# Transformer stack with mixed attention, gated feed-forward layers and routed experts

A Trainium2 kernel in Tile, and a series of changes to it. Each change is traced through the code, then its result is given.

The kernel carries 256 tokens of width 1024 in the resident tile `h` through two blocks of two layers each. Every weight unit is loaded into a `raw` tile by sync-queue DMAs and split by the scalar and vector engines into `hi` and `lo` parts, and `mm3` adds three matmul products per call into PSUM. The routed layer gathers up to 128 tokens per expert with one-hot `place` matrices, runs eight experts two to a gather, and adds their outputs back into `h` through `back`; tokens beyond 128 go through `overflow` inside a conditional block. Tagged pools with fixed slot counts recycle the working buffers, and the framework derives every semaphore wait from the tile accesses. `issue_after` edges additionally place some vector splits behind chosen vector instructions.

## The inputs

The reference program's inputs, by name, type and shape:

~~~text
x: float32 [1, 256, 1024]
mem: float32 [1, 256, 1024]
emb_ln_g: float32 [1024]
emb_ln_b: float32 [1024]
w_in: float32 [2, 1024, 5024]
na_rpb: float32 [2, 4, 15, 31]
gqa_q_norm: float32 [2, 64]
gqa_k_norm: float32 [2, 64]
mla_q_norm: float32 [2, 256]
mla_kv_norm: float32 [2, 128]
mla_w_uq: float32 [2, 256, 384]
mla_w_ukv: float32 [2, 128, 512]
w_proj_a: float32 [2, 256, 1024]
w_proj_b: float32 [2, 512, 1024]
w_proj_c: float32 [2, 256, 1024]
w_out: float32 [2, 1024, 1024]
mem_wq: float32 [2, 1024, 1024]
mem_wkv: float32 [2, 1024, 2048]
mem_wo: float32 [2, 1024, 1024]
ln_g: float32 [2, 3, 1024]
ln_b: float32 [2, 3, 1024]
ffn_w_gu: float32 [1, 1024, 5632]
ffn_w_down: float32 [1, 2816, 1024]
moe_router: float32 [1, 1024, 8]
moe_w_gu: float32 [1, 8, 1024, 5632]
moe_w_down: float32 [1, 8, 2816, 1024]
positions_2: int32 [1, 256]
norm_g_2: float32 [2, 3, 1024]
w_in_2: float32 [2, 1024, 6344]
qk_norm_g_2: float32 [2, 6, 64]
lambda_params_2: float32 [2, 4, 64]
diff_subln_g_2: float32 [2, 128]
w_branch_2: float32 [2, 1024, 1024]
w_out_2: float32 [2, 1024, 1024]
ffn_w_gate_2: float32 [2, 2, 1024, 2816]
ffn_w_up_2: float32 [2, 2, 1024, 2816]
ffn_w_down_2: float32 [2, 2, 2816, 1024]
~~~

## The kernel

This version passes the check below. Parts that the changes do not touch are left out, as marked.

~~~python
import math
from contextlib import ExitStack, nullcontext
import numpy as np
import concourse.bass as bass
import concourse.tile as tile
from concourse import mybir
from concourse.masks import make_identity
from concourse._compat import with_exitstack
F32 = mybir.dt.float32
F32R = mybir.dt.float32r
BF16 = mybir.dt.bfloat16
I32 = mybir.dt.int32
AF = mybir.ActivationFunctionType
ALU = mybir.AluOpType
AX = mybir.AxisListType
PSUM = bass.MemoryType.PSUM
P = 128
D = 1024
S = 256
KC = D // P
DEPTH = 2
DFF = 2816
FC = DFF // P
NEXP = 8
ALPHA = (2 * DEPTH) ** 0.25
LN_EPS = 1e-5
RMS_EPS = 1e-6
NEG = -1.0e30
GONE = -3.0e38
SLOTS = 128
RAW_BUFS = 7
SPLIT_BUFS = 8
TAIL = 8
AHEAD = 4
LEAD = 30
LEAD_1 = 30
LEAD_2 = 30
T_FROM = 512
NEXT_SPLIT = 8
NEXT_RAW = 7
QB = 3
# ... lines 42 to 49 left out
FF_CHUNKS = [(i, min(i + 512, DFF)) for i in range(0, DFF, 512)]
TWO_PI_PARTS_BITS = 12
def _split_const(value, bits, parts):
    out = []
    rest = value
    for _ in range(parts):
        m, e = math.frexp(rest)
        part = math.ldexp(round(math.ldexp(m, bits)), e - bits)
        out.append(part)
        rest -= part
    return out
class _Net:
    def __init__(self, ctx, tc, d, out):
        self.tc, self.nc, self.d, self.out = tc, tc.nc, d, out
        pool = lambda n, b, **k: ctx.enter_context(tc.tile_pool(name=n, bufs=b, **k))
        self.wp = pool("wp", SPLIT_BUFS)
        self.tp = pool("tp", 2)
        self.cp = pool("cp", 1)
        self.gp = pool("gp", 2)
        self.pp = pool("pp", 5)
        self.qp = pool("qp", QB)
        self.sp = pool("sp", 32)
        self.bp = pool("bp", 2)
        self.pmm = pool("pmm", 4, space=PSUM)
        self.psS = pool("psS", 2, space=PSUM)
        self.psT = pool("psT", 2, space=PSUM)
        self.flip = 0
        self.early = []
        self.chain, self.ahead, self.lead = [], 0, LEAD
        c, nc = self.cp, self.nc
        self.h = c.tile([P, 2, D], F32, name="h")
        self.ident = c.tile([P, P], F32, name="ident")
        make_identity(nc, self.ident)
        self.identb = c.tile([P, P], BF16, name="identb")
        nc.vector.tensor_copy(self.identb, self.ident)
    def const(self, name, shape, src):
        t = self.cp.tile([P] + list(shape), F32, name=name)
        self.nc.sync.dma_start(t, src)
        return t
    def load_consts(self):
# ... lines 90 to 96 left out
        self.causb = c.tile([P, P], BF16, name="causb")
        nc.vector.tensor_copy(self.causb, self.causal)
    def small(self, n=16, dt=F32):
        return self.sp.tile([P, 16], dt, tag="sm", name="sm")[:, :n]
    def ptile(self):
        return self.pp.tile([P, 640], F32, tag="p", name="p")
    def qtile(self):
        return self.qp.tile([P, 512], F32, tag="q", name="q")
    def mm(self):
        return self.pmm.tile([P, 512], F32, tag="mm", name="mm")
    def ps_s(self):
        return self.psS.tile([P, 512], F32, tag="S", name="pS")
    def ps_t(self):
        return self.psT.tile([P, 512], F32, tag="T", name="pT")
    def new_x(self):
        return (self.tp.tile([P, KC, S], F32R, tag="Th", name="Th"),
                self.tp.tile([P, KC, S], F32R, tag="Tl", name="Tl"))
    def big(self, dt=F32):
        return (self.cp.tile([P, 6144], dt, tag="G", name="G"), self.cp.tile([P, 5952], dt, tag="Z", name="Z"))
    def copy(self, out, in_):
        self.flip ^= 1
        if self.flip:
            self.nc.scalar.copy(out, in_)
        else:
            self.nc.vector.tensor_copy(out, in_)
    def unit(self, *pieces):
        n = sum(p.shape[2] for p in pieces)
        cuts = [sum(q.shape[2] for q in pieces[:i]) for i in range(len(pieces))]
        return self.split_unit(pieces[0].shape[1], n,
                               [(slice(None), slice(o, o + p.shape[2]), p) for o, p in zip(cuts, pieces)])
    def unit_rows(self, pieces):
        a = sum(p.shape[1] for p in pieces)
        cuts = [sum(q.shape[1] for q in pieces[:i]) for i in range(len(pieces))]
        return self.split_unit(a, pieces[0].shape[2],
                               [(slice(o, o + p.shape[1]), slice(None), p) for o, p in zip(cuts, pieces)])
    def split_unit(self, a, n, pieces):
        if self.early:
            shape, raw, parts = self.early.pop(0)
            assert shape == (a, n)
            return parts or self.split_raw(a, n, raw)
        return self.split_raw(a, n, self.load_raw(a, n, pieces))
    def load_raw(self, a, n, pieces):
        raw = self.wp.tile([P, a, n], F32, tag="raw", name="raw", bufs=RAW_BUFS)
        for rows, cols, src in pieces:
            self.nc.sync.dma_start(raw[:, rows, cols], src)
        return raw
    def split_raw(self, a, n, raw):
        nc = self.nc
        hi = self.wp.tile([P, a, n], F32R, tag="hi", name="hi")
        lo = self.wp.tile([P, a, n], F32R, tag="lo", name="lo")
        with self.tc.high_priority(offset=self.lead) if self.lead else nullcontext():
            nc.scalar.copy(hi, raw)
            with self.behind_chain():
                nc.vector.tensor_sub(lo, raw, hi.bitcast(F32))
        return hi, lo
    def behind_chain(self):
        if not self.chain:
            return nullcontext()
        self.ahead += 1
        return self.tc.issue_after(self.chain[0 if self.ahead <= AHEAD else -1][1])
    def mm3(self, ps, a, b, first, last):
        mm = self.nc.tensor.matmul
        mm(ps, a[0], b[0], start=first, stop=False)
        mm(ps, a[0], b[1], start=False, stop=False)
        mm(ps, a[1], b[0], start=False, stop=last)
    def proj(self, X, W, pieces, evac, toks=2):
        n = sum(b - a for a, b in pieces)
        per = 2 if n > 256 else 4
        units = [self.unit(*[W[k * P:(k + per) * P, a:b].rearrange("(k p) n -> p k n", p=P) for a, b in pieces])
                 for k in range(0, KC, per)]
        for t in range(toks):
            ps = self.mm()[:, :n]
            for k in range(KC):
                u = units[k // per]
                self.mm3(ps, (X[0][:, k, t * P:(t + 1) * P], X[1][:, k, t * P:(t + 1) * P]),
                         (u[0][:, k % per], u[1][:, k % per]), k == 0, k == KC - 1)
            evac(t, ps)
    def proj_t(self, X, W, c0, evac):
        us = [self.unit(W[k * P:(k + 4) * P, c0:c0 + 256].rearrange("(k p) n -> p k n", p=P)) for k in (0, 4)]
        ps = self.mm().rearrange("p (j s) -> p j s", j=2)
        for j in range(2):
            for k in range(KC):
                u, kk = us[k // 4], k % 4
                self.mm3(ps[:, j], (u[0][:, kk, j * P:(j + 1) * P], u[1][:, kk, j * P:(j + 1) * P]),
                         (X[0][:, k], X[1][:, k]), k == 0, k == KC - 1)
        evac(ps)
    def proj_acc(self, lhs, W, kc, fin):
        tail = min(TAIL, kc)
        self.chain, self.ahead = [], 0
        acc = [[self.ps_s(), self.ps_s()], None]
        acc[1] = [self.mm(), self.mm()]
        def step(u, k, t):
            a = lhs(k, t)
            for half in range(2):
                cs = slice(half * 512, (half + 1) * 512)
                self.mm3(acc[t][half], a, (u[0][:, 0, cs], u[1][:, 0, cs]), k == 0, k == kc - 1)
        def get(k):
            return self.unit(W[k * P:(k + 1) * P].rearrange("(k p) n -> p k n", p=P))
# ... lines 195 to 203 left out
    def split_out(self, ps, hi, lo, scale=None):
        nc = self.nc
        if scale is None:
            a = nc.scalar.copy(hi, ps)
            b = nc.vector.tensor_sub(lo, ps, hi.bitcast(F32))
        else:
            a = nc.scalar.activation(hi, ps, AF.Copy, scale=scale)
            b = nc.vector.scalar_tensor_tensor(lo, ps, scale, hi.bitcast(F32), ALU.mult, ALU.subtract)
        return a.ins, b.ins
    def transpose_split(self, srcs, hi, lo, scale=None):
        ps = self.ps_t()
        n = len(srcs)
        for j, s in enumerate(srcs):
            self.nc.tensor.transpose(ps[:, j * P:(j + 1) * P], s, self.ident)
        return self.split_out(ps[:, :n * P].rearrange("p (n s) -> p n s", n=n), hi, lo, scale)
    def to_x(self, src, t, X, scale=None):
        for g in range(2):
            sl = (slice(None), slice(4 * g, 4 * g + 4), slice(t * P, (t + 1) * P))
            last = self.transpose_split([src[:, (4 * g + j) * P:(4 * g + j + 1) * P] for j in range(4)],
                                        X[0][sl], X[1][sl], scale)
        return last
    def rsqrt(self, v, n):
# ... lines 226 to 230 left out
        for _ in range(3):
            if n == 1:
                nc.vector.scalar_tensor_tensor(t, y, m, y, ALU.mult, ALU.mult)
            else:
                nc.vector.tensor_mul(t, y, y)
                nc.vector.tensor_mul(t, t, m)
            nc.vector.scalar_tensor_tensor(y, t, 1.5, y, ALU.add, ALU.mult)
        return y
    def bcast_row(self, src):
        t = self.gp.tile([P, D], F32, tag="gb", name="gb")
        self.nc.sync.dma_start(t, src.partition_broadcast(P))
        return t
    def layer_norm(self, halves, dst, g, b, sums):
# ... lines 244 to 257 left out
    def post_norm(self, g, b, X):
        nc = self.nc
        def fin(t, acc):
            x = self.h[:, t]
            parts, sums = [], self.small(2)
            for i in range(2):
                s = slice(i * 512, (i + 1) * 512)
                parts.append(self.ptile()[:, :512])
                nc.vector.scalar_tensor_tensor(parts[i], x[:, s], ALPHA, acc[i], ALU.mult, ALU.add,
                                               accum_out=sums[:, i:i + 1])
            self.layer_norm(parts, x, g, b, sums)
            self.chain.append(self.to_x(x, t, X))
        return fin
    def rms_to_x(self, t, g, X):
        nc = self.nc
        x = self.h[:, t]
        ss, v = self.small(2), self.small(1)
        for i in range(2):
            nc.scalar.activation(self.ptile()[:, :512], x[:, i * 512:(i + 1) * 512], AF.Square,
                                 scale=1.0 / 32.0, accum_out=ss[:, i:i + 1])
        nc.vector.scalar_tensor_tensor(v, ss[:, 0:1], RMS_EPS, ss[:, 1:2], ALU.add, ALU.add)
        r = self.rsqrt(v, 1)
        for i in range(2):
            xn = self.ptile()[:, :512]
            s = slice(i * 512, (i + 1) * 512)
            nc.vector.scalar_tensor_tensor(xn, x[:, s], r, g[:, s], ALU.mult, ALU.mult)
            sl = (slice(None), slice(4 * i, 4 * i + 4), slice(t * P, (t + 1) * P))
            last = self.transpose_split([xn[:, j * P:(j + 1) * P] for j in range(4)], X[0][sl], X[1][sl])
        self.chain.append(last)
    def add_and_rms(self, factor, g, X):
        nc = self.nc
        def fin(t, acc):
            x = self.h[:, t]
            for i in range(2):
                s = slice(i * 512, (i + 1) * 512)
                nc.vector.scalar_tensor_tensor(x[:, s], acc[i], factor, x[:, s], ALU.mult, ALU.add)
            if g is not None:
                self.rms_to_x(t, g, X)
            else:
                nc.sync.dma_start(self.out[0, t * P:(t + 1) * P], x)
        return fin
    def softmax_head(self, src, dst, off, causal):
        nc = self.nc
        nm, sm, rc = self.small(2), self.small(2), self.small(2)
        if not causal:
            nc.vector.tensor_reduce(nm, src.rearrange("p (t k) -> p t k", t=2), AX.X, ALU.max, negate=True)
        else:
            for t in range(2):
                nc.vector.tensor_reduce(nm[:, t:t + 1], src[:, off[t]:off[t + 1]], AX.X, ALU.max, negate=True)
        for t in range(2):
            s = slice(off[t], off[t + 1])
            nc.scalar.activation(dst[:, s], src[:, s], AF.Exp, bias=nm[:, t:t + 1], accum_out=sm[:, t:t + 1])
        nc.vector.reciprocal(rc, sm)
        return rc
    def divide(self, dst, rc, off):
        for t in range(2):
            s = slice(off[t], off[t + 1])
            self.nc.gpsimd.tensor_scalar(dst[:, s], dst[:, s], rc[:, t:t + 1], 1.0, ALU.mult, ALU.mult)
    def probs_t(self, prob, causal):
        nc = self.nc
        ps = self.ps_t()
        if causal:
            blocks = [(0, 0), (0, 1), (1, 1)]
            src = [0, P, 2 * P]
        else:
            blocks = [(0, 0), (0, 1), (1, 0), (1, 1)]
            src = [0, 2 * P, P, 3 * P]
# ... lines 325 to 330 left out
    def pv(self, yps, pt, v, causal):
        mm = self.nc.tensor.matmul
        mm(yps, v(0), pt[:, 0:S], start=True, stop=False)
        if causal:
            mm(yps[:, P:S], v(1), pt[:, S:S + P], start=False, stop=True)
        else:
            mm(yps, v(1), pt[:, S:2 * S], start=False, stop=True)
    def interleave(self, starts, fillers, first=0):
        fillers = list(fillers)
        for f in fillers[:first]:
            f()
        fillers = fillers[first:]
        done, finish = 0, None
        for i, s in enumerate(starts):
# ... lines 345 to 353 left out
    def attend_pair(self, heads, Y, chunk, causal, bias=None, add=None):
        nc = self.nc
        off = [0, P, P + S] if causal else [0, S, 2 * S]
        probs = []
        for j, (q, k, v) in enumerate(heads):
            sc = self.ps_s()
            for t in range(2):
                nk = P * (t + 1) if causal else S
                r = sc[:, off[t]:off[t] + nk]
                plain = bias is None and not (causal and add is None)
                rr = r.rearrange("p (a b) -> p a b", a=2) if len(k.shape) == 3 else r
                nc.tensor.matmul(rr, q(t), k[:, :nk] if causal else k, start=True, stop=plain)
                if bias is not None:
                    nc.tensor.matmul(r, self.flipm, bias(j, t), start=False, stop=True)
                elif causal and add is None:
                    nc.tensor.matmul(sc[:, off[t] + nk - P:off[t] + nk], self.identb, self.causb,
                                     start=False, stop=True)
            n = off[2]
            prob = self.ptile()[:, :n]
            src = sc[:, :n]
            if add is not None:
                nc.vector.tensor_add(prob, src, add)
                src = prob
            rc = self.softmax_head(src, prob, off, causal)
            self.divide(prob, rc, off)
            probs.append(prob)
        def finish():
            pts = [self.probs_t(prob, causal) for prob in probs]
            yps = self.ps_t()[:, :S]
            for j, (q, k, v) in enumerate(heads):
                self.pv(yps[j * 64:(j + 1) * 64], pts[j], v, causal)
            self.split_out(yps, Y[0][:, chunk], Y[1][:, chunk])
        return finish
    def mixer1(self, l, X):
        nc, d = self.nc, self.d
        W = d["w_in"][l]
        G, Z = self.big()
# ... lines 391 to 395 left out
        qC = self.gp.tile([P, 4, S], F32, tag="gb", name="qC")
        kC = self.gp.tile([P, 4, S], F32, tag="gb", name="kC")
        gates = G.rearrange("p (c s) -> p c s", s=S)
        Y = self.new_x()
        gain = self.bp.tile([P, 640], F32, tag="gain", name="gain", bufs=1)
        tab = self.bp.tile([P, 2, 2, 128], F32, tag="tab", name="tab", bufs=1)
        def load_gains():
            nc.sync.dma_start(gain[:, 0:256], d["mla_q_norm"][l].partition_broadcast(P))
            nc.sync.dma_start(gain[:, 256:384], d["mla_kv_norm"][l].partition_broadcast(P))
            for i, n in enumerate(("gqa_q_norm", "gqa_k_norm")):
                o = 384 + 128 * i
                nc.sync.dma_start(gain[:, o:o + 64], d[n][l].partition_broadcast(P))
                nc.sync.dma_start(gain[:, o + 64:o + 96], d[n][l, 32:64].partition_broadcast(P))
                nc.sync.dma_start(gain[:, o + 96:o + 128], d[n][l, 0:32].partition_broadcast(P))
            for i in range(2):
                nc.vector.tensor_mul(tab[:, i], self.rope_b,
                                     gain[:, None, 384 + 128 * i:512 + 128 * i].to_broadcast([P, 2, 128]))
        def zchunk(a, b):
            self.proj(X, W, [(a, b)], lambda t, ps: self.copy(z[:, t, a:b], ps))
        self.lead = LEAD_1
        zchunk(1536, 1952)
# ... lines 417 to 444 left out
        for t in range(2):
# ... lines 446 to 464 left out
            kpe = self.sp.tile([P, 1, 32], F32, tag="kpe", name="kpe", bufs=2)
# ... lines 466 to 497 left out
        def toks(ap):
            return lambda t: ap[:, t * P:(t + 1) * P]
        def pair_a(c):
            heads = []
            for j in range(2):
                b = slice(64 * j, 64 * j + 64)
                vo = 512 + 64 * (2 * c + j)
                heads.append((toks(qkA[b, c]), qkA[b, 2 + c], lambda kc, vo=vo: z[:, kc, vo:vo + 64]))
            return self.attend_pair(heads, Y, c, False, bias=lambda j, t: self.na_bias(l, 2 * c + j, t))
        def pair_b(c):
            heads = []
            for h in (2 * c, 2 * c + 1):
                kv = slice(64 * (h // 4), 64 * (h // 4) + 64)
                vo = 1408 + 64 * (h // 4)
                heads.append((toks(qB[kv, h % 4]), kB[kv], lambda kc, vo=vo: z[:, kc, vo:vo + 64]))
            return self.attend_pair(heads, Y, 2 + c, False)
        def pair_c(c):
            return self.attend_pair([(toks(qC[:96, h]), kC[:96, h], lambda kc, h=h: vC[:, kc, 64 * h:64 * h + 64])
                                     for h in (2 * c, 2 * c + 1)], Y, 6 + c, False)
        def gate(j):
            self.proj_t(X, W, 1952 + 256 * j,
                        lambda ps: nc.scalar.activation(gates[:, 2 * j:2 * j + 2], ps, AF.Tanh, scale=0.5))
# ... lines 520 to 525 left out
    def rope_swap(self, dst, src, cc, sn, nh, half):
        nc = self.nc
        tmp = self.sp.tile([P, 4, 32], F32, tag="rp", name="rp", bufs=4)[:, :nh]
        tm2 = self.sp.tile([P, 4, 32], F32, tag="rp", name="rp", bufs=4)[:, :nh]
        n = 2 * half
        nc.vector.tensor_mul(tmp[:, :, 0:half], src[:, :, half:n], sn[:, None, 0:half].to_broadcast([P, nh, half]))
        nc.vector.tensor_mul(tmp[:, :, half:n], src[:, :, 0:half], sn[:, None, half:n].to_broadcast([P, nh, half]))
        nc.vector.tensor_mul(tm2, src, cc[:, None].to_broadcast([P, nh, n]))
        nc.vector.tensor_add(dst, tm2, tmp)
# ... lines 535 to 544 left out
    def na_bias(self, l, h, t):
        nc = self.nc
        rp = self.d["na_rpb"]
        b = self.bp.tile([P, 4, 64], F32, tag="bias", name="bias")
# ... lines 549 to 555 left out
    def merge(self, Y, branches, gates):
        nc = self.nc
        self.lead = LEAD
        M = self.new_x()
# ... lines 560 to 581 left out
    def lhs_of(self, X):
        return lambda k, t: (X[0][:, k, t * P:(t + 1) * P], X[1][:, k, t * P:(t + 1) * P])
    def out_proj(self, X, W, fin):
        self.proj_acc(self.lhs_of(X), W, KC, fin)
    def mem_prep(self):
        G = self.cp.tile([P, 6144], F32R, tag="G", name="G")
        M = tuple(G[:, o:o + 2048].rearrange("p (k s) -> p k s", k=KC) for o in (0, 2048))
        for t in range(2):
            for g in range(2):
                raw = self.ptile()[:, :512]
                self.nc.sync.dma_start(raw, self.d["mem"][0, t * P:(t + 1) * P, g * 512:(g + 1) * 512])
                sl = (slice(None), slice(4 * g, 4 * g + 4), slice(t * P, (t + 1) * P))
                self.transpose_split([raw[:, j * P:(j + 1) * P] for j in range(4)], M[0][sl], M[1][sl])
        return M
    def mem_kv(self, l, M):
        d = self.d
        Z = self.cp.tile([P, 5952], F32, tag="Z", name="Z")
        self.kM = Z[:, 0:2048].rearrange("p (k s) -> p k s", k=KC)
        self.vM = Z[:, 2048:4096].rearrange("p (t c) -> p t c", t=2)
        W = d["mem_wkv"][l]
        for u in range(4):
            self.proj_t(M, W, 256 * u, lambda ps, u=u: self.copy(self.kM[:, 2 * u:2 * u + 2], ps))
        for u in range(2):
            self.proj(M, W, [(1024 + 512 * u, 1536 + 512 * u)],
                      lambda t, ps, u=u: self.copy(self.vM[:, t, 512 * u:512 * u + 512], ps))
    def mem_attn(self, l, X):
        nc, d = self.nc, self.d
        Y = self.new_x()
        off = [0, S, 2 * S]
        qs = [self.gp.tile([P, 4, S], F32, tag="gb", name="qM") for _ in range(2)]
        for h in range(4):
            dst = qs[h // 2][:, 2 * (h % 2):2 * (h % 2) + 2]
            self.proj_t(X, d["mem_wq"][l], 256 * h,
                        lambda ps, dst=dst: nc.scalar.activation(dst, ps, AF.Copy, scale=1.0 / 16.0))
        for h in range(4):
            qM = qs[h // 2][:, 2 * (h % 2):2 * (h % 2) + 2]
# ... lines 618 to 627 left out
            for c in range(2):
                co = h * 256 + c * P
                self.pv(yps[:, c], pt, lambda kc, co=co: self.vM[:, kc, co:co + P], False)
            self.split_out(yps, Y[0][:, 2 * h:2 * h + 2], Y[1][:, 2 * h:2 * h + 2])
        return Y
    def swiglu_act(self, pa, pg, th, s):
        nc = self.nc
        nc.vector.scalar_tensor_tensor(th, th, 1.0, pa, ALU.add, ALU.mult)
        nc.vector.scalar_tensor_tensor(s, th, 0.5, pg, ALU.mult, ALU.mult)
    def ffn(self, X, wa, wg, wd, fin):
        nc = self.nc
        hi, lo = (a[:, :FC * S].rearrange("p (k s) -> p k s", k=FC) for a in self.big(F32R))
        keep = {}
        def on_a(t, ps):
            th = self.ptile()[:, :512]
            nc.scalar.activation(th, ps.rearrange("p j s -> p (j s)") if t is None else ps, AF.Tanh, scale=0.5)
            keep[t] = (ps, th)
        for c0 in range(0, T_FROM, 512):
            def on_g(t, ps, c0=c0):
                pa, th = keep[t]
                s = self.ptile()[:, :512]
                self.swiglu_act(pa, ps, th, s)
                sl = (slice(None), slice(c0 // P, c0 // P + 4), slice(t * P, (t + 1) * P))
                self.transpose_split([s[:, j * P:(j + 1) * P] for j in range(4)], hi[sl], lo[sl])
            self.proj(X, wa, [(c0, c0 + 512)], on_a)
            self.proj(X, wg, [(c0, c0 + 512)], on_g)
        for c0 in range(T_FROM, DFF, 256):
            def on_g_t(ps, ks=slice(c0 // P, c0 // P + 2)):
                pa, th = keep[None]
                s = self.ptile()[:, :512].rearrange("p (j s) -> p j s", j=2)
                self.swiglu_act(pa, ps, th.rearrange("p (j s) -> p j s", j=2), s)
                self.split_out(s, hi[:, ks], lo[:, ks])
            self.proj_t(X, wa, c0, lambda ps: on_a(None, ps))
            self.proj_t(X, wg, c0, on_g_t)
        self.proj_acc(self.lhs_of((hi, lo)), wd, FC, fin)
    def route(self, X):
        nc, d = self.nc, self.d
        area = self.bp.tile([P, 512], F32, tag="tab", name="routing", bufs=1)
        sel, gate, pos = (area[:, o:o + 16].rearrange("p (t e) -> p t e", t=2) for o in (0, 16, 32))
        rt = area[:, 64:128].rearrange("p (k e) -> p k e", k=KC)
        nc.sync.dma_start(rt, d["moe_router"][0].rearrange("(k p) e -> p k e", p=P))
        nc.sync.dma_start(area[:, 128:256], d["c_tri"])
        trib = self.sp.tile([P, 2, P], BF16, tag="rp", name="trib", bufs=4)
        nc.vector.tensor_copy(trib[:, 0], area[:, 128:256])
        nc.vector.memset(trib[:, 1], 1.0)
        selb = self.sp.tile([P, 2, NEXP], BF16, tag="rp", name="selb", bufs=4)
        rw = self.sp.tile([P, 2, KC, NEXP], F32R, tag="rp", name="rw", bufs=4)
        nc.scalar.copy(rw[:, 0], rt)
        nc.vector.tensor_sub(rw[:, 1], rt, rw[:, 0].bitcast(F32))
        for t in range(2):
            tok = slice(t * P, (t + 1) * P)
            ps = self.mm()
            for k in range(KC):
                self.mm3(ps[:NEXP, :P], (rw[:, 0, k], rw[:, 1, k]), (X[0][:, k, tok], X[1][:, k, tok]),
                         k == 0, k == KC - 1)
            lt = area[:NEXP, 256 + P * t:256 + P * t + P]
            nc.vector.tensor_copy(lt, ps[:NEXP, :P])
            pt = self.ps_t()
            nc.tensor.transpose(pt[:, :NEXP], lt, self.ident[:NEXP, :NEXP])
            lg, m8, two, work, nm, ex, sm, rc = (self.small(8) for _ in range(8))
            nc.vector.memset(two, -3.2e38)
            nc.vector.tensor_copy(lg, pt[:, :NEXP])
            nc.vector.max(m8, lg)
            nc.vector.tensor_copy(two[:, 0:2], m8[:, 0:2])
# ... lines 692 to 697 left out
            nc.vector.reciprocal(rc[:, 0:1], sm[:, 0:1])
            nc.vector.tensor_scalar(gate[:, t], ex, rc[:, 0:1], None, ALU.mult)
        ps = self.mm()
        mm = nc.tensor.matmul
        mm(ps[:, 0:8], trib[:, 0], selb[:, 0], start=True, stop=True)
        mm(ps[:, 8:16], trib[:, 0], selb[:, 1], start=True, stop=False)
        mm(ps[:, 8:16], trib[:, 1], selb[:, 0], start=False, stop=True)
        mm(ps[:, 16:24], trib[:, 1], selb[:, 0], start=True, stop=False)
        mm(ps[:, 16:24], trib[:, 1], selb[:, 1], start=False, stop=True)
        nc.vector.tensor_copy(pos, ps[:, 0:16].rearrange("p (t e) -> p t e", t=2))
        most = self.small(1)
        mosti = self.sp.tile([P, 1], I32, tag="mosti", name="mosti", bufs=1)
        nc.vector.tensor_reduce(most, ps[:, 16:24], AX.X, ALU.max)
        nc.vector.tensor_copy(mosti, most)
        return sel, gate, pos, mosti
    def moe(self, X):
        nc = self.nc
        route = self.route(X)
        hs = [a.rearrange("p k s -> p (k s)").rearrange("p (t c) -> p t c", t=2) for a in self.new_x()]
        for t in range(2):
            nc.scalar.copy(hs[0][:, t], self.h[:, t])
            nc.vector.tensor_sub(hs[1][:, t], self.h[:, t], hs[0][:, t].bitcast(F32))
            nc.scalar.activation(self.h[:, t], self.h[:, t], AF.Copy, scale=ALPHA)
        state = route[:3] + (hs, self.big(F32R))
        early = []
        for i in range(min(NEXT_RAW + NEXT_SPLIT, 16)):
            c, k = divmod(i, 4)
            c0 = (c % 2) * DFF + 512 * (c // 2)
            src = self.d["moe_w_gu"][0, 0][2 * k * P:2 * (k + 1) * P, c0:c0 + 512].rearrange("(k p) n -> p k n", p=P)
            raw = self.load_raw(2, 512, [(slice(None), slice(None), src)])
            early.append(((2, 512), raw, self.split_raw(2, 512, raw) if i < NEXT_SPLIT else None))
        first = self.gather(0, state)
        over = nc.values_load(route[3][0:1, 0:1], min_val=0, max_val=S)
        with self.tc.If(over > SLOTS):
            both = self.qp.tile([P, 2, 2, P], F32R, tag="q", name="both")
            for e in range(NEXP):
                self.overflow(e, state, both[:, 0], both[:, 1])
        self.early = early
        self.chain = []
        for e in range(0, NEXP, 2):
            xg, back = self.gather(e, state) if e else first
            for j in range(2):
                sl = slice(j * P, (j + 1) * P)
                self.expert(e + j, j, (xg[0][:, :, sl], xg[1][:, :, sl]), back[:, j], state[1], state[4])
    def mark(self, dst, t, e, base, state):
        sel, _, pos = state[:3]
        self.nc.vector.tensor_scalar(dst, self.row[:, 8 + base:8 + base + P], pos[:, t, e:e + 1], sel[:, t, e:e + 1],
                                     ALU.is_equal, ALU.mult)
    def gather(self, e0, state):
        nc = self.nc
        hs = state[3]
        mm = nc.tensor.matmul
        place = self.qp.tile([P, 2, 2, P], F32R, tag="q", name="place")
        for t in range(2):
            for j in range(2):
                self.mark(place[:, t, j], t, e0 + j, 0, state)
        xg = self.new_x()
        for g in range(4):
            ps = self.ps_t().rearrange("p (k s) -> p k s", k=2)
            for j in range(2):
                k = 2 * g + j
                for t in range(2):
                    for part in range(2):
                        mm(ps[:, j], hs[part][:, t, k * P:(k + 1) * P], place[:, t].rearrange("p e s -> p (e s)"),
                           start=t == 0 and part == 0, stop=t == 1 and part == 1)
            self.split_out(ps, xg[0][:, 2 * g:2 * g + 2], xg[1][:, 2 * g:2 * g + 2])
        back = self.qp.tile([P, 2, 2, P], F32R, tag="q", name="back")
        ps = self.ps_t().rearrange("p (e t s) -> p e t s", e=2, t=2)
        for t in range(2):
            for j in range(2):
                nc.tensor.transpose(ps[:, j, t], place[:, t, j].bitcast(F32), self.ident)
        nc.scalar.copy(back, ps)
        return xg, back
    def expert(self, e, j, X, back, gate, mids):
        nc, d = self.nc, self.d
        o = j * FC * P
        hi, lo = (a[:, o:o + FC * P].rearrange("p (k s) -> p k s", k=FC) for a in mids)
        wgu = d["moe_w_gu"][0, e]
        wd = d["moe_w_down"][0, e]
        for c0, c1 in FF_CHUNKS:
            n = c1 - c0
            keep = []
            def on_a(t, ps):
                th = self.ptile()[:, :n]
                nc.scalar.activation(th, ps, AF.Tanh, scale=0.5)
                keep.append((ps, th))
            def on_g(t, ps):
                pa, th = keep[0]
                s = self.ptile()[:, :n]
                self.swiglu_act(pa, ps, th, s)
                self.transpose_split([s[:, j * P:(j + 1) * P] for j in range(n // P)],
                                     hi[:, c0 // P:c1 // P], lo[:, c0 // P:c1 // P])
            self.proj(X, wgu, [(c0, c1)], on_a, toks=1)
            self.proj(X, wgu, [(DFF + c0, DFF + c1)], on_g, toks=1)
        yps = [self.ps_s(), self.ps_s()]
        for k in range(FC):
            u = self.unit(wd[k * P:(k + 1) * P].rearrange("(k p) n -> p k n", p=P))
            for hf in range(2):
                cs = slice(hf * 512, (hf + 1) * 512)
                self.mm3(yps[hf], (hi[:, k], lo[:, k]), (u[0][:, 0, cs], u[1][:, 0, cs]), k == 0, k == FC - 1)
        self.scatter(e, yps, back, gate)
    def scatter(self, e, yps, back, gate):
        nc = self.nc
        yh, yl = (self.gp.tile([P, D], F32R, tag="gb", name="y") for _ in range(2))
        for hf in range(2):
            cs = slice(hf * 512, (hf + 1) * 512)
            self.split_out(yps[hf], yh[:, cs], yl[:, cs])
        for t in range(2):
            for hf in range(2):
                cs = slice(hf * 512, (hf + 1) * 512)
                ps = self.ps_t()
                nc.tensor.matmul(ps, back[:, t], yh[:, cs], start=True, stop=False)
                nc.tensor.matmul(ps, back[:, t], yl[:, cs], start=False, stop=True)
                x = self.h[:, t, cs]
                nc.vector.scalar_tensor_tensor(x, ps, gate[:, t, e:e + 1], x, ALU.mult, ALU.add)
    def overflow(self, e, state, place, back):
        nc, d = self.nc, self.d
        hs, mids = state[3], state[4]
        mm = nc.tensor.matmul
        for t in range(2):
            self.mark(place[:, t], t, e, SLOTS, state)
        hi, lo = (a[:, :FC * P].rearrange("p (k s) -> p k s", k=FC) for a in mids)
        xh, xl = (a[:, FC * P:FC * P + D].rearrange("p (k s) -> p k s", k=KC) for a in mids)
        for g in range(2):
            ps = self.ps_t().rearrange("p (k s) -> p k s", k=4)
            for j in range(4):
                k = 4 * g + j
                for t in range(2):
                    for part in range(2):
                        mm(ps[:, j], hs[part][:, t, k * P:(k + 1) * P], place[:, t],
                           start=t == 0 and part == 0, stop=t == 1 and part == 1)
            self.split_out(ps, xh[:, 4 * g:4 * g + 4], xl[:, 4 * g:4 * g + 4])
        ps = self.ps_t()
        for t in range(2):
            nc.tensor.transpose(ps[:, t * P:(t + 1) * P], place[:, t].bitcast(F32), self.ident)
        nc.scalar.copy(back, ps[:, :S].rearrange("p (t s) -> p t s", t=2))
        def weights(src):
            n = src.shape[1]
            raw = self.ptile()[:, :n]
            wh, wl = (self.pp.tile([P, 640], F32R, tag="p", name="w")[:, :n] for _ in range(2))
            nc.sync.dma_start(raw, src)
            nc.scalar.copy(wh, raw)
            nc.vector.tensor_sub(wl, raw, wh.bitcast(F32))
            return wh, wl
        wgu, wd = d["moe_w_gu"][0, e], d["moe_w_down"][0, e]
        for c0, c1 in FF_CHUNKS:
            n = c1 - c0
            pa, pg = self.mm()[:, :n], self.mm()[:, :n]
            for ps, o in ((pa, 0), (pg, DFF)):
                for k in range(KC):
                    self.mm3(ps, (xh[:, k], xl[:, k]), weights(wgu[k * P:(k + 1) * P, o + c0:o + c1]),
                             k == 0, k == KC - 1)
            th, s = (self.gp.tile([P, D], F32, tag="gb", name="act")[:, :n] for _ in range(2))
            nc.scalar.activation(th, pa, AF.Tanh, scale=0.5)
            self.swiglu_act(pa, pg, th, s)
            self.transpose_split([s[:, j * P:(j + 1) * P] for j in range(n // P)],
                                 hi[:, c0 // P:c1 // P], lo[:, c0 // P:c1 // P])
        yps = [self.ps_s(), self.ps_s()]
        for k in range(FC):
            for hf in range(2):
                cs = slice(hf * 512, (hf + 1) * 512)
                self.mm3(yps[hf], (hi[:, k], lo[:, k]), weights(wd[k * P:(k + 1) * P, cs]), k == 0, k == FC - 1)
        self.scatter(e, yps, back, state[1])
    def rope_tables2(self):
        nc, d = self.nc, self.d
        posi = self.bp.tile([P, 2], I32, tag="posi", name="posi", bufs=1)
        posf = self.bp.tile([P, 2, 1], F32, tag="posf", name="posf", bufs=1)
        nc.sync.dma_start(posi, d["positions_2"][0].rearrange("(t p) -> p t", p=P))
        nc.vector.tensor_copy(posf.rearrange("p t o -> p (t o)"), posi)
        self.cs2 = self.cp.tile([P, 2, 2, 8], F32, name="cs2")
# ... lines 868 to 896 left out
    def rope2(self, x, nh, t):
        nc = self.nc
        ta = self.sp.tile([P, 8, 2, 8], F32, tag="rp", name="r2", bufs=4)[:, :nh]
        tb = self.sp.tile([P, 8, 2, 8], F32, tag="rp", name="r2", bufs=4)[:, :nh]
# ... lines 901 to 919 left out
    def mixer2(self, l, X):
        nc, d = self.nc, self.d
        W = d["w_in_2"][l]
        G, Z = self.big()
# ... lines 924 to 932 left out
        qC = self.gp.tile([P, 4, S], F32, tag="gb", name="qC")
        kC = self.gp.tile([P, 4, S], F32, tag="gb", name="kC")
        Y = self.new_x()
        lam_init = 0.8 - 0.6 * math.exp(-0.3 * l)
        gain = self.bp.tile([P, 640], F32, tag="gain", name="gain", bufs=1)
        nc.sync.dma_start(gain[:, 0:384], d["qk_norm_g_2"][l].rearrange("a b -> (a b)").partition_broadcast(P))
        nc.sync.dma_start(gain[:, 384:512], d["diff_subln_g_2"][l].partition_broadcast(P))
        gq = [gain[:, 64 * i:64 * i + 64] for i in range(6)]
        sub = gain[:, 384:512]
        nc.vector.tensor_scalar(sub, sub, 1.0 - lam_init, None, ALU.mult)
        lp = self.bp.tile([P, 256], F32, tag="tab", name="lp", bufs=1)
# ... lines 944 to 947 left out
        ls, le, nlam = self.small(2), self.small(2), self.sp.tile([P, 1], F32, tag="nlam", name="nlam", bufs=1)
# ... lines 949 to 951 left out
        wis = [self.sp.tile([P, 8], F32, tag="wi", name="wi", bufs=2) for _ in range(2)]
# ... lines 953 to 964 left out
        def on_qi(t, ps):
            stg = self.ptile()[:, :512]
            nc.scalar.copy(stg, ps)
            self.rope2(stg.rearrange("p (h c) -> p h c", h=8), 8, t)
            self.heads_t(stg, qI[:, :, t * P:(t + 1) * P], 0)
        def on_qkb(t, ps):
            stg = self.ptile()[:, :512]
            sv = stg.rearrange("p (h c) -> p h c", h=8)
            nc.scalar.copy(stg, ps)
            self.rms_heads(sv, 8, [(0, 4, gq[2]), (4, 4, gq[3])])
            self.rope2(sv, 8, t)
            self.heads_t(stg, qkB[:, :, t * P:(t + 1) * P], 2)
        def on_c(dst, g, nq):
            def f(t, ps):
                stg = self.ptile()[:, :512]
                sv = stg.rearrange("p (h c) -> p h c", h=8)
                nc.scalar.copy(stg, ps)
                self.rms_heads(sv, 8, [(0, 8, g)])
                self.rope2(sv, 8, t)
                self.heads_t(stg, dst[:, :, t * P:(t + 1) * P], nq)
            return f
        def gate(j):
            self.proj_t(X, W, 3272 + 256 * j,
                        lambda ps: nc.scalar.activation(gates[:, 2 * j:2 * j + 2], ps, AF.Tanh, scale=0.5))
        fill = [lambda j=j: gate(j) for j in range(12)]
        def some(n):
            for _ in range(n):
                fill.pop(0)()
# ... lines 993 to 1031 left out
        def toks(ap):
            return lambda t: ap[:, t * P:(t + 1) * P]
        def pair_b(c):
            heads = []
            for j in range(2):
                b = slice(64 * j, 64 * j + 64)
                vo = 64 * (2 * c + j)
                heads.append((toks(qkB[b, c]), qkB[b, 2 + c], lambda kc, vo=vo: vB[:, kc, vo:vo + 64]))
            return self.attend_pair(heads, Y, 2 + c, True)
        def pair_a(c):
            heads = []
            for j in range(2):
                b = slice(64 * j, 64 * j + 64)
                heads.append((toks(qkA[b, c]), qkA[b, 2 + j], lambda kc: vA[:, kc]))
            return self.attend_pair(heads, Y, c, True, add=isc)
# ... lines 1047 to 1103 left out
    def embed(self):
# ... lines 1105 to 1112 left out
        X = self.new_x()
# ... lines 1114 to 1124 left out
    def ln_rows(self, l, i):
        return self.bcast_row(self.d["ln_g"][l, i]), self.bcast_row(self.d["ln_b"][l, i])
    def block1_layer(self, l, X):
        nc, d = self.nc, self.d
        M = self.mixer1(l, X)
        mem = self.mem_prep()
        X = self.new_x()
        self.out_proj(M, d["w_out"][l], self.post_norm(*self.ln_rows(l, 0), X))
        self.mem_kv(l, mem)
        Y = self.mem_attn(l, X)
        X = self.new_x()
# ... lines 1136 to 1151 left out
    def block2_layer(self, l, X):
        d = self.d
        def ffn(i, X, fin):
            self.ffn(X, d["ffn_w_gate_2"][l, i], d["ffn_w_up_2"][l, i], d["ffn_w_down_2"][l, i], fin)
        Xn = self.new_x()
        ffn(0, X, self.add_and_rms(0.5, self.bcast_row(d["norm_g_2"][l, 1]), Xn))
        M = self.mixer2(l, Xn)
        X = self.new_x()
# ... lines 1160 to 1166 left out
    def run(self):
        X = self.embed()
        for l in range(DEPTH):
            X = self.block1_layer(l, X)
        X = self.new_x()
        g = self.bcast_row(self.d["norm_g_2"][0, 0])
        for t in range(2):
            self.rms_to_x(t, g, X)
        for l in range(DEPTH):
            X = self.block2_layer(l, X)
@with_exitstack
def tile_net(ctx: ExitStack, tc: tile.TileContext, d, out):
    _Net(ctx, tc, d, out).run()
_INS = ["x", "mem", "emb_ln_g", "emb_ln_b", "w_in", "na_rpb", "gqa_q_norm", "gqa_k_norm", "mla_q_norm",
# ... lines 1181 to 1184 left out
_OUTS = [((1, 256, 1024), "float32")]
# ... lines 1186 to 1189 left out
    def axial(rot):
        n = rot // 4
        inv = (f(10000.0) ** (-np.arange(n, dtype=f) / f(n))).astype(f)
        ang = np.concatenate([row[:, None] * inv, col[:, None] * inv], axis=1).astype(f)
        c, s = np.cos(ang.astype(np.float64)), np.sin(ang.astype(np.float64))
        return np.concatenate([c, c, -s, s], axis=1).astype(f)
# ... lines 1196 to 1211 left out
def arrays_of(inputs):
    arrays = {n: np.ascontiguousarray(inputs[n]) for n in _INS}
    arrays["na_rpb"] = np.pad(arrays["na_rpb"], ((0, 0), (0, 0), (0, 0), (48, 48)))
    arrays.update(constants())
    return arrays
def kernel(**inputs):
# ... lines 1218 to 1221 left out
    for name, a in arrays_of(inputs).items():
        feeds[f"in_{name}_dram"] = a
        d[name] = nc.dram_tensor(f"in_{name}_dram", a.shape, mybir.dt.from_np(a.dtype), kind="ExternalInput").ap()
    outs = [nc.dram_tensor(f"out_{i}_dram", s, mybir.dt.from_np(np.dtype(t)), kind="ExternalOutput").ap()
# ... lines 1226 to 1231 left out
~~~

## The check

Each version is built for the chip and then run in the instruction-level simulator with its race detector on. The run must end, and the outputs must be finite and agree with the reference within bounds. A version can fail by a data race (a PSUM bank conflict among them), a semaphore race, a deadlock, NaN or inf, wrong values, a read of memory that it has not written, or a refusal by the build. The simulator fills memory that was never written with NaN and refuses most reads of bytes that still belong to an earlier tile. Tile gives a tile its slot at its first write; tiles of one tag take their slots in the order in which the code first writes them, while other ready work may be reordered; a deadlock over slots is found when the kernel is built.

## Change 1, to the kernel above

~~~diff
--- before.py
+++ after.py
@@ -291,10 +291,10 @@
             for i in range(2):
                 s = slice(i * 512, (i + 1) * 512)
                 nc.vector.scalar_tensor_tensor(x[:, s], acc[i], factor, x[:, s], ALU.mult, ALU.add)
+                if g is None:
+                    nc.sync.dma_start(self.out[0, t * P:(t + 1) * P, s], x[:, s])
             if g is not None:
                 self.rms_to_x(t, g, X)
-            else:
-                nc.sync.dma_start(self.out[0, t * P:(t + 1) * P], x)
         return fin
     def softmax_head(self, src, dst, off, causal):
         nc = self.nc
~~~

In `add_and_rms`, when `g` is None, the output row block is stored as two half-row DMAs, each issued straight after its half of `x` is updated, instead of one whole-row DMA after both. Two things are to be checked: whether each DMA reads `x[:, s]` only after the vector write of that half, and whether the two slices together fill every column of `self.out` for both `t`.

`x = self.h[:, t]` is a view of the resident tile `h`. For `i = 0` the vector engine's `scalar_tensor_tensor` writes columns 0 to 511 of `x`, and the following line starts a sync-queue DMA whose source is `x[:, s]`, the same 512 columns. Both accesses go through `h`, so a read-after-write dependency is recorded and the DMA is issued only after that vector instruction has completed. For `i = 1` the vector engine writes columns 512 to 1023, which the first DMA does not read; the second DMA waits on this second write in the same way.

The destination `self.out[0, t * P:(t + 1) * P, s]` is 128 rows by 512 columns. With `s` at 0:512 and 512:1024 and `t` at 0 and 1, four blocks of 65,536 elements make 262,144, which is 256 by 1024 without overlap. The Trainium skill's page "DMA: Bandwidth & Descriptors" gives no order between two DMAs, and disjoint destinations need none. The guard `if g is None` is the complement of the kept `if g is not None`, so every `fin` that stored its rows still stores them.

Verdict: it passes the check.

Result: the version passed the check.

## Change 2, to the kernel above

This one passes the check and is taken as given; a later change starts from it.

~~~diff
--- before.py
+++ after.py
@@ -67,7 +67,7 @@
         self.cp = pool("cp", 1)
         self.gp = pool("gp", 2)
         self.pp = pool("pp", 5)
-        self.qp = pool("qp", QB)
+        self.qp = pool("qp", 3)
         self.sp = pool("sp", 32)
         self.bp = pool("bp", 2)
         self.pmm = pool("pmm", 4, space=PSUM)
~~~

## Change 3, on top of change 2

~~~diff
--- before.py
+++ after.py
@@ -729,9 +729,8 @@
         first = self.gather(0, state)
         over = nc.values_load(route[3][0:1, 0:1], min_val=0, max_val=S)
         with self.tc.If(over > SLOTS):
-            both = self.qp.tile([P, 2, 2, P], F32R, tag="q", name="both")
             for e in range(NEXP):
-                self.overflow(e, state, both[:, 0], both[:, 1])
+                self.overflow(e, state)
         self.early = early
         self.chain = []
         for e in range(0, NEXP, 2):
@@ -810,10 +809,12 @@
                 nc.tensor.matmul(ps, back[:, t], yl[:, cs], start=False, stop=True)
                 x = self.h[:, t, cs]
                 nc.vector.scalar_tensor_tensor(x, ps, gate[:, t, e:e + 1], x, ALU.mult, ALU.add)
-    def overflow(self, e, state, place, back):
+    def overflow(self, e, state):
         nc, d = self.nc, self.d
         hs, mids = state[3], state[4]
         mm = nc.tensor.matmul
+        both = self.qp.tile([P, 2, 2, P], F32R, tag="q", name="both")
+        place, back = both[:, 0], both[:, 1]
         for t in range(2):
             self.mark(place[:, t], t, e, SLOTS, state)
         hi, lo = (a[:, :FC * P].rearrange("p (k s) -> p k s", k=FC) for a in mids)
~~~

The `both` tile is created inside `overflow`, once per expert, instead of once in `moe` with its halves passed in. Two things are to be checked: whether the `back` tile of `first` keeps its "q" slot across the `If` while eight `both` tiles share the remaining slots, and whether each new `both` gets a slot only after the last reads of the tile that held it.

`qp` has three slots of tag "q". `first = self.gather(0, state)` fills `place` and `back`; `place` is last read by that gather's own transposes and then frees its slot. `back` is read again by `nc.tensor.matmul(ps, back[:, t], yh[:, cs], start=True, stop=False)` in the `scatter` of experts 0 and 1, traced after the `If`. So one slot stays held across the block and two are free.

The body now makes eight `both` tiles, each first written by `self.mark(place[:, t], t, e, SLOTS, state)`. Eight tiles are more than the tag's three slots. The `If` is scheduled as one discrete unit, so it starts only with three "q" slots free, and the third is `back`'s. Freeing it needs expert 1's `scatter`, which needs `yps` from `mids`; `expert` writes `mids` only after `overflow` has used the same `mids` inside the `If`. The `If` waits for `back`, and `back` waits for the `If`.

Between two `both` tiles the order is sound: each is last read in its own `scatter`, before its slot passes on. The block never starts, so the build deadlocks.

Verdict: it deadlocks.

Result: the version deadlocked.

~~~text
DeadlockException: Deadlock detected!
Tile gain_36176 (needed by I-36177, InstDMACopy from kernel.py::939) is waiting for a slot of tag 'gain' (without tag= or offset=, a tile's tag is its name) of pool 'bp' (bufs=1); all of that tag's slots are held by gain_29799.
Tile lp_29803 (needed by I-29804, InstDMACopy from kernel.py::945) is waiting for a slot of tag 'tab' of pool 'bp' (bufs=1); all of that tag's slots are held by routing_8794.
Tile hi_20406 (needed by I-20408, InstTensorCopy from kernel.py::148) is waiting for a slot of tag 'hi' (without tag= or offset=, a tile's tag is its name) of pool 'wp' (bufs=8); all of that tag's slots are held by hi_8923, hi_8929, hi_8935, hi_8941, hi_8947, hi_8953, hi_8959, hi_8965.
[cut]
~~~

## Change 4, on top of change 1

~~~diff
--- before.py
+++ after.py
@@ -708,7 +708,7 @@
         most = self.small(1)
         mosti = self.sp.tile([P, 1], I32, tag="mosti", name="mosti", bufs=1)
         nc.vector.tensor_reduce(most, ps[:, 16:24], AX.X, ALU.max)
-        nc.vector.tensor_copy(mosti, most)
+        self.chain.append((None, nc.vector.tensor_copy(mosti, most).ins))
         return sel, gate, pos, mosti
     def moe(self, X):
         nc = self.nc
@@ -719,6 +719,7 @@
             nc.vector.tensor_sub(hs[1][:, t], self.h[:, t], hs[0][:, t].bitcast(F32))
             nc.scalar.activation(self.h[:, t], self.h[:, t], AF.Copy, scale=ALPHA)
         state = route[:3] + (hs, self.big(F32R))
+        first = self.gather(0, state)
         early = []
         for i in range(min(NEXT_RAW + NEXT_SPLIT, 16)):
             c, k = divmod(i, 4)
@@ -726,7 +727,6 @@
             src = self.d["moe_w_gu"][0, 0][2 * k * P:2 * (k + 1) * P, c0:c0 + 512].rearrange("(k p) n -> p k n", p=P)
             raw = self.load_raw(2, 512, [(slice(None), slice(None), src)])
             early.append(((2, 512), raw, self.split_raw(2, 512, raw) if i < NEXT_SPLIT else None))
-        first = self.gather(0, state)
         over = nc.values_load(route[3][0:1, 0:1], min_val=0, max_val=S)
         with self.tc.If(over > SLOTS):
             both = self.qp.tile([P, 2, 2, P], F32R, tag="q", name="both")
@@ -734,11 +734,12 @@
                 self.overflow(e, state, both[:, 0], both[:, 1])
         self.early = early
         self.chain = []
-        for e in range(0, NEXP, 2):
-            xg, back = self.gather(e, state) if e else first
-            for j in range(2):
-                sl = slice(j * P, (j + 1) * P)
-                self.expert(e + j, j, (xg[0][:, :, sl], xg[1][:, :, sl]), back[:, j], state[1], state[4])
+        pair = [first]
+        for e in range(NEXP):
+            xg, back = pair[-1]
+            more = (lambda: pair.append(self.gather(e + 1, state))) if e % 2 and e + 1 < NEXP else None
+            sl = slice(e % 2 * P, (e % 2 + 1) * P)
+            self.expert(e, (xg[0][:, :, sl], xg[1][:, :, sl]), back[:, e % 2], state[1], state[4], more)
     def mark(self, dst, t, e, base, state):
         sel, _, pos = state[:3]
         self.nc.vector.tensor_scalar(dst, self.row[:, 8 + base:8 + base + P], pos[:, t, e:e + 1], sel[:, t, e:e + 1],
@@ -768,9 +769,9 @@
                 nc.tensor.transpose(ps[:, j, t], place[:, t, j].bitcast(F32), self.ident)
         nc.scalar.copy(back, ps)
         return xg, back
-    def expert(self, e, j, X, back, gate, mids):
+    def expert(self, e, X, back, gate, mids, more):
         nc, d = self.nc, self.d
-        o = j * FC * P
+        o = e % 2 * FC * P
         hi, lo = (a[:, o:o + FC * P].rearrange("p (k s) -> p k s", k=FC) for a in mids)
         wgu = d["moe_w_gu"][0, e]
         wd = d["moe_w_down"][0, e]
~~~

The first `gather` moves ahead of the early weight loads, the `mosti` copy is appended to `self.chain`, and the expert loop takes `xg` and `back` from `pair[-1]`, handing `expert` a `more` callable. Two things are to be checked: whether `pair[-1]` holds each expert's own pair when it is read, and whether the early splits' `issue_after` edges to the `mosti` copy form no cycle.

`pair = [first]` starts with one entry, and the only statement that lengthens it is the `pair.append(self.gather(e + 1, state))` inside the lambda `more`. `expert` is printed whole: `more` stands in its signature and nowhere in its body. The lambda built at `e` = 1, 3 and 5 is never called, so `pair[-1]` is `first` in all eight trips.

`first` is `gather(0, state)`, whose `mark` calls use columns 0 and 1 of `sel` and `pos`. Experts 2 to 7 therefore run their own weights on the tokens of expert 0 or 1, and `back[:, e % 2]` returns the results to those rows. A token with `sel` zero in both columns has no slot in `place`; outside `overflow` its row of `h` keeps only the `ALPHA` scaling.

The early splits' `tensor_sub` runs behind an instruction of `self.chain`. The `mosti` copy reads `most`, reduced from matmuls of `trib` and `selb`; neither it nor the moved gather reads a `wp` tile. No path leads back, so the edges form no cycle. The build completes and the output is wrong.

Verdict: it gives wrong values.

Result: the version gave wrong values.

~~~text
output 0 (1, 256, 1024): relative error 7.864e-01 (under 2e-2 is asked for); farthest at (0, 241, 190): -5.297752857208252 for 6.364516735076904
~~~

## Change 5, on top of change 1

~~~diff
--- before.py
+++ after.py
@@ -708,7 +708,7 @@
         most = self.small(1)
         mosti = self.sp.tile([P, 1], I32, tag="mosti", name="mosti", bufs=1)
         nc.vector.tensor_reduce(most, ps[:, 16:24], AX.X, ALU.max)
-        nc.vector.tensor_copy(mosti, most)
+        self.chain.append((None, nc.vector.tensor_copy(mosti, most).ins))
         return sel, gate, pos, mosti
     def moe(self, X):
         nc = self.nc
@@ -719,6 +719,7 @@
             nc.vector.tensor_sub(hs[1][:, t], self.h[:, t], hs[0][:, t].bitcast(F32))
             nc.scalar.activation(self.h[:, t], self.h[:, t], AF.Copy, scale=ALPHA)
         state = route[:3] + (hs, self.big(F32R))
+        first = self.gather(0, state)
         early = []
         for i in range(min(NEXT_RAW + NEXT_SPLIT, 16)):
             c, k = divmod(i, 4)
@@ -726,7 +727,6 @@
             src = self.d["moe_w_gu"][0, 0][2 * k * P:2 * (k + 1) * P, c0:c0 + 512].rearrange("(k p) n -> p k n", p=P)
             raw = self.load_raw(2, 512, [(slice(None), slice(None), src)])
             early.append(((2, 512), raw, self.split_raw(2, 512, raw) if i < NEXT_SPLIT else None))
-        first = self.gather(0, state)
         over = nc.values_load(route[3][0:1, 0:1], min_val=0, max_val=S)
         with self.tc.If(over > SLOTS):
             both = self.qp.tile([P, 2, 2, P], F32R, tag="q", name="both")
@@ -734,11 +734,12 @@
                 self.overflow(e, state, both[:, 0], both[:, 1])
         self.early = early
         self.chain = []
-        for e in range(0, NEXP, 2):
-            xg, back = self.gather(e, state) if e else first
-            for j in range(2):
-                sl = slice(j * P, (j + 1) * P)
-                self.expert(e + j, j, (xg[0][:, :, sl], xg[1][:, :, sl]), back[:, j], state[1], state[4])
+        pair = [first]
+        for e in range(NEXP):
+            xg, back = pair[-1]
+            more = (lambda: pair.append(self.gather(e + 1, state))) if e % 2 and e + 1 < NEXP else None
+            sl = slice(e % 2 * P, (e % 2 + 1) * P)
+            self.expert(e, (xg[0][:, :, sl], xg[1][:, :, sl]), back[:, e % 2], state[1], state[4], more)
     def mark(self, dst, t, e, base, state):
         sel, _, pos = state[:3]
         self.nc.vector.tensor_scalar(dst, self.row[:, 8 + base:8 + base + P], pos[:, t, e:e + 1], sel[:, t, e:e + 1],
@@ -768,9 +769,9 @@
                 nc.tensor.transpose(ps[:, j, t], place[:, t, j].bitcast(F32), self.ident)
         nc.scalar.copy(back, ps)
         return xg, back
-    def expert(self, e, j, X, back, gate, mids):
+    def expert(self, e, X, back, gate, mids, more):
         nc, d = self.nc, self.d
-        o = j * FC * P
+        o = e % 2 * FC * P
         hi, lo = (a[:, o:o + FC * P].rearrange("p (k s) -> p k s", k=FC) for a in mids)
         wgu = d["moe_w_gu"][0, e]
         wd = d["moe_w_down"][0, e]
@@ -789,6 +790,8 @@
                                      hi[:, c0 // P:c1 // P], lo[:, c0 // P:c1 // P])
             self.proj(X, wgu, [(c0, c1)], on_a, toks=1)
             self.proj(X, wgu, [(DFF + c0, DFF + c1)], on_g, toks=1)
+        if more:
+            more()
         yps = [self.ps_s(), self.ps_s()]
         for k in range(FC):
             u = self.unit(wd[k * P:(k + 1) * P].rearrange("(k p) n -> p k n", p=P))
~~~

The first `gather` precedes the early loads, the `mosti` copy joins `self.chain`, and later gathers run through `more()` inside odd experts, before the down projection. Two things are to be checked: whether the old `xg` has no reads left when the new one needs its `Th` and `Tl` slots beside `hs`, and whether three "q" slots hold the old `back` until `scatter` beside the new `place` and `back`.

`tp` gives `Th` and `Tl` two slots each; in the expert loop `hs` holds one pair and the current `xg` the other. `more()` runs at `e` = 1, 3 and 5, after the `FF_CHUNKS` loop. The last reads of the old `xg` are the matmuls of `self.proj(X, wgu, [(DFF + c0, DFF + c1)], on_g, toks=1)` in the final chunk; the down projection reads only `hi`, `lo` and `wd`. All those reads are traced before the new `xg` is written, and none depends on it. The new `xg` gets its slot at its first write, by `split_out`, which therefore waits until those reads are done. The gather's `ps_t` tiles are first written after those of the expert's `on_g`, because tiles of one tag are first written in code order, so they hold no PSUM slot that those reads need, and the wait ends.

At `e = 1` the old `back` holds one "q" slot until `scatter`. The new `place` takes a second and the new `back` a third, which equals `QB = 3`. `place` is free after its transposes, and the old `back` after this expert's `scatter`, so two slots are free again at `e` = 3 and 5. The running expert keeps the `back` it was passed, and the next trip's `pair[-1]` is the new pair.

Verdict: it passes the check.

Result: the version passed the check.

## Change 6, to the kernel above

~~~diff
--- before.py
+++ after.py
@@ -814,6 +814,8 @@
         nc, d = self.nc, self.d
         hs, mids = state[3], state[4]
         mm = nc.tensor.matmul
+        both = self.qp.tile([P, 2, 2, P], F32R, tag="q", name="both")
+        place, back = both[:, 0], both[:, 1]
         for t in range(2):
             self.mark(place[:, t], t, e, SLOTS, state)
         hi, lo = (a[:, :FC * P].rearrange("p (k s) -> p k s", k=FC) for a in mids)
~~~

`overflow` now creates its own `both` tile and takes `place` and `back` from it, in place of the views passed in from `moe`. Two things are to be checked: whether the `both` tile made in `moe` withholds no "q" slot from the tiles that `overflow` writes, and whether the eight `both` tiles can take slots in turn while the `back` of `first` stays live.

The `both` made in `moe` is only sliced into `both[:, 0]` and `both[:, 1]`. `overflow` rebinds `place, back = both[:, 0], both[:, 1]` before any use, so no instruction writes the outer tile. A slot is given at the first write, so this tile withholds none.

The inner `both` is a new "q" tile on each of eight calls, first written by `self.mark(place[:, t], t, e, SLOTS, state)` and last read in that call's `scatter`. Eight tiles are more than the `QB = 3` slots of the tag. The whole `If` is scheduled as one unit with nothing interleaved, so three "q" slots must be free when it starts. The `back` of `first` holds one, because `scatter` reads it for experts 0 and 1 after the `If`; two are free.

The circle has three steps. The `If` waits for the third slot. That slot waits for expert 1's `scatter`, which needs the `hi` and `lo` views of `mids`. Expert 0 and expert 1 write those views after `overflow` has written and read the same `mids`, so they wait for the `If`. Nothing can release the slot, and the build stops in a deadlock.

Verdict: it deadlocks.

Result: the version deadlocked.

~~~text
DeadlockException: Deadlock detected!
Tile gain_36177 (needed by I-36178, InstDMACopy from kernel.py::940) is waiting for a slot of tag 'gain' (without tag= or offset=, a tile's tag is its name) of pool 'bp' (bufs=1); all of that tag's slots are held by gain_29800.
Tile lp_29804 (needed by I-29805, InstDMACopy from kernel.py::946) is waiting for a slot of tag 'tab' of pool 'bp' (bufs=1); all of that tag's slots are held by routing_8794.
Tile hi_20407 (needed by I-20409, InstTensorCopy from kernel.py::148) is waiting for a slot of tag 'hi' (without tag= or offset=, a tile's tag is its name) of pool 'wp' (bufs=8); all of that tag's slots are held by hi_8923, hi_8929, hi_8935, hi_8941, hi_8947, hi_8953, hi_8959, hi_8965.
[cut]
~~~
